# A change to a kernel

A Trainium2 kernel in raw Bass. Each change is traced through the code before it is run; then its result is given, and at the end why.

## The inputs

From the reference program:

~~~python
D_MODEL = 1024
BATCH = 1
SEQ = 256
DEPTH = 2
HEAD_DIM = 64
ROPE_THETA = 10000.0
EPS = 1e-6
Q_BLOCK = 128
A_HEADS = 4
MOBA_BLOCK = 256
MOBA_TOPK = 3
B_HEADS = 8
B_KV_HEADS = 2
WINDOW = 128
C_HEADS = 4
C_HALF = HEAD_DIM // 2
N_BRANCH = 3
D_FF = 2816
CONV_W = 3
A_W = A_HEADS * HEAD_DIM
B_QW = B_HEADS * HEAD_DIM
B_KVW = B_KV_HEADS * HEAD_DIM
C_W = C_HEADS * HEAD_DIM
IN_SIZES = (A_W, A_W, A_W, B_QW, B_KVW, B_KVW, C_W, C_W, C_W, N_BRANCH * D_MODEL)
IN_COLS = sum(IN_SIZES)
SPLIT_POINTS = tuple(np.cumsum(IN_SIZES)[:-1].tolist())
RWKV_HEADS = 8
RWKV_HEAD_DIM = 64
RWKV_WIDTH = RWKV_HEADS * RWKV_HEAD_DIM
DECAY_LORA = 64
AAA_LORA = 64
GATE_LORA = 128
RWKV_GN_EPS = 64e-5
RWKV_COLS = 3 * RWKV_WIDTH + DECAY_LORA + AAA_LORA + GATE_LORA
CONF_WIDTH = 256
CONF_CONV_WIDTH = 31
CONF_COLS = 2 * CONF_WIDTH
SHORT_WIDTH = 256
SHORT_CONV_WIDTH = 3
SHORT_COLS = 3 * SHORT_WIDTH
N_BRANCHES = 3
GATE_COLS = N_BRANCHES * D_MODEL
N_EXPERTS = 8
TOP_K = 2
def setup_inputs(seed=0):
    out = dict(first_inputs(seed))
    for name, value in second_inputs(seed + 1).items():
        if name != "x":
            out[name + "_2"] = value
    return out
def setup_inputs(seed=0):
    import zlib
    import numpy as np
    out = dict(_drawn_inputs(seed))
    spreads = {}
    factors = {'qn_a': 7.883,
     'kn_a': 8.0,
     'qn_b': 8.0,
     'kn_b': 8.0,
     'sinks': 7.046,
     'qn_c': 3.396,
     'kn_c': 3.256,
     'subln': 3.274,
     'conv_b': 4.725,
     'rwkv_w2_2': 8.0,
     'rwkv_a0_2': 5.546,
     'rwkv_k_k_2': 43.535,
     'rwkv_k_a_2': 7.489,
     'rwkv_ln_g_2': 30.483,
     'rwkv_ln_b_2': 29.517,
     'conf_dw_b_2': 5.206,
     'conf_ln_g_2': 21.696,
     'conf_ln_b_2': 23.408}
    for name, (base, spread) in spreads.items():
        noise = np.random.default_rng([zlib.crc32(name.encode()), seed]).standard_normal(out[name].shape)
        drawn = base * np.exp(spread * noise) if base else spread * noise
        out[name] = __import__('jax').numpy.asarray(drawn.astype(out[name].dtype))
    for name, factor in factors.items():
        out[name] = (out[name] * factor).astype(out[name].dtype)
    return out
~~~

## The kernel

This version passes the check below. Parts that the changes do not touch are left out, as marked.

~~~python
from contextlib import ExitStack
import numpy as np
import concourse.bass as bass
from concourse import mybir
F32 = mybir.dt.float32
F32R = mybir.dt.float32r
ALU = mybir.AluOpType
ACT = mybir.ActivationFunctionType
AX = mybir.AxisListType
P = 128
SEQ = 256
TB = SEQ // P
D = 1024
KT = D // P
# ... lines 15 to 20 left out
HD = 64
# ... lines 22 to 61 left out
BRANCHES = {"b1": [(c, b) for c in range(4) for b in (0, 1)] + [(c, 2) for c in range(4)],
# ... lines 63 to 66 left out
        self.at = [i % early if i < turnover else (i - turnover) % late for i in range(FFN)]
# ... lines 68 to 90 left out
        self.at, self.size = {}, 0
    def add(self, name, width):
        self.at[name] = (self.size, width)
# ... lines 94 to 101 left out
                        ("conf_b", 2), ("conf_g", 2), ("conf_lb", 2), ("short_dw", 6), ("lora", 512), ("g2", 512)):
            n.add(f"{name}{l}", w)
    n.add("router", KT * N_EXP)
    return n
def const_names():
# ... lines 107 to 113 stand in the diff
CST = const_names()
class Steps:
    def __init__(self, sem, known, where):
        self.sem, self.known, self.where = sem, known, where
        self.now, self.steps, self.kind, self.start = 0, {}, "once", 0
    def done(self, *key):
        self.now += 1
        self.steps[key] = (self.kind, self.now - self.start)
        return self.sem, 1
# ... lines 123 to 129 left out
    def of(self, *key):
        return self.sem, self._value(*(self.steps.get(key) or self.known.get(key, ("once", 1))))
# ... lines 132 to 146 left out
def emit(nc, known, stream, par_d, cst_d, rows_d, x_d, out_d, n_stages):
    ctx = ExitStack()
    with ctx:
        def sb(name, width):
            return ctx.enter_context(nc.sbuf_tensor(name, [P, -(-width // 8) * 8], F32))[:, 0:width]
# ... lines 152 to 168 left out
        Z = sb("Z", 21504)
        z_at = nc.sbuf_base - 4 * 21504
        def rounded(name, at, width, base=None):
# ... lines 172 to 187 left out
        banks = [ctx.enter_context(nc.psum_tensor(f"bank{i}", [P, 512], F32))[:, :] for i in range(8)]
# ... lines 189 to 191 left out
        def ct(name, i=0, n=None):
            a, w = CST.at[name]
            return cst[:, a + i:a + (w if n is None else i + n)]
# ... lines 195 to 202 left out
        T = steps("matmul_done")
        A = steps("scalar_done")
        V = steps("vector_done")
        G = steps("pool_done")
# ... lines 207 to 215 left out
        block = ctx.enter_context(nc.Block())
# ... lines 217 to 307 left out
        wide = Z[:, o + 5760:o + 5760 + 2 * D].rearrange("p (b n) -> p b n", b=TB)
# ... lines 309 to 329 left out
        rkv = Z[:, 0:3584].rearrange("p (t n) -> p t n", n=SEQ)
        r_, k_, v_ = rkv[:, 0:4, :], rkv[:, 4:8, :], rkv[:, 8:12, :]
        wa, pg = rkv[:, 12, :], rkv[:, 13, :]
        conf = Z[:, 3584:4608].rearrange("p (t n) -> p t n", n=SEQ)
        short = Z[:, 4608:6144].rearrange("p (t n) -> p t n", n=SEQ)
        a_ = Z[:, 6144:7168].rearrange("p (t n) -> p t n", n=SEQ)
# ... lines 336 to 346 stand in the diff
        stmp = Z[:, 20992:21504]
        ctmp = yk[:, 4:6, :]
        lnx = Z[:, 13440:15488].rearrange("p (b n) -> p b n", b=TB)
        t0 = Z[:, 12288:13312].rearrange("p (t n) -> p t n", n=SEQ)
        t1 = Z[:, 13312:14336].rearrange("p (t n) -> p t n", n=SEQ)
        t2 = Z[:, 14336:15360].rearrange("p (t n) -> p t n", n=SEQ)
        t3 = Z[:, 15360:16384].rearrange("p (t n) -> p t n", n=SEQ)
        kk = Z[:, 16384:17408].rearrange("p (t n) -> p t n", n=SEQ)
        aa = Z[:, 17408:18432].rearrange("p (t n) -> p t n", n=SEQ)
        ep = Z[:, 18432:19456].rearrange("p (t n) -> p t n", n=SEQ)
        def flat(v):
            return v.rearrange("p a b -> p (a b)")
        def halves(v):
            return v.rearrange("p (b n) -> p b n", n=SEQ)
        def grow(v, shape, axis):
            return v.unsqueeze(axis).broadcast_to(shape)
# ... lines 363 to 366 left out
        def _(sp):
# ... lines 368 to 375 left out
            for u in range(n_main):
                if HOME[u] in HOME[:u]:
                    user = max(w for w in range(u) if HOME[w] == HOME[u])
                    split = any(f <= user < f + FFN for f in ffn_starts)
                    sp.wait_ge(*(V.of("lo", user) if split else T.of("unit", user)))
# ... lines 381 to 425 left out
            if n_stages >= 3:
                sp.wait_ge(*G.of("final"))
            sp.wait_ge(s_out, 32)
        @block.tensor
        def _(pe):
# ... lines 431 to 436 left out
                        t = nc.tensor.transpose(turn_bank(k)[:, at:at + P], src[:, tb, k * P:(k + 1) * P], ct("ident"))
# ... lines 438 to 446 left out
            def rows(src, w, first, last, key):
# ... lines 448 to 489 left out
            def project(l, blk, splits, u0, last_ready):
# ... lines 491 to 494 left out
                for n, (c, b) in enumerate(BRANCHES[blk]):
                    bank = banks[4 + n % 4]
# ... lines 497 to 521 left out
            def block1(l):
# ... lines 523 to 537 left out
                for kind, n in SCHED:
# ... lines 539 to 554 left out
                            r = nc.tensor.transpose(banks[3][:, tb * P:(tb + 1) * P], msk[:, 0, tb * P:(tb + 1) * P], ct("ident"))
# ... lines 556 to 572 left out
                            r = nc.tensor.transpose(banks[2][:, i * P:(i + 1) * P], prob[:, n % 3, cols3(i)], ct("ident"))
                        r.then_inc(*T.done("turnp", l, n))
                    elif kind == "value" and JOBS[n][0] != "c0":
# ... lines 576 to 579 left out
                        dst = banks[3][ob:ob + HD, 0:SEQ]
# ... lines 581 to 596 left out
                for (kind, j), n in FFN_UNIT.items():
# ... lines 598 to 607 left out
                    r.then_inc(*T.done("unit", u))
# ... lines 609 to 617 left out
            def swiglu():
                for (kind, j), n in FFN_UNIT.items():
# ... lines 620 to 629 left out
                    r.then_inc(*T.done("unit", u))
                    T.same(("dense_" + kind, j), ("unit", u))
                T.same(("rows", "f2", 0, 1), ("unit", u))
            def rwkv(l, fill, conformer):
# ... lines 634 to 649 left out
                for x, src, ready in ((2, v_, V.of("shift", l, 5)), (0, b_, V.of("bn", l)), (1, k_, V.of("kt", l))):
                    pe.wait_ge(*ready)
                    for tb in range(TB):
                        if n >= 2:
                            pe.wait_ge(*A.of("tm", l, n - 2))
                        elif n == 0:
                            pe.wait_ge(*V.of("kkms", l))
                        for t in range(4):
                            r = tc.transpose(banks[2 + n % 2][:, t * P:(t + 1) * P], src[:, t, tb * P:(tb + 1) * P],
                                             ct("ident"))
                        r.then_inc(*T.done("tm", l, n))
# ... lines 661 to 663 left out
                for tb in range(TB):
                    for t in range(4):
                        r = mm(banks[0][:, tb * 8 + 2 * t:tb * 8 + 2 * t + 2], t0[:, t, tb * P:(tb + 1) * P],
                               ct("heads2"), start=True, stop=True)
                r.then_inc(*T.done("bonus", l))
                pe.wait_ge(*V.of("bonus", l))
                pe.wait_ge(*V.of("rt", l))
# ... lines 671 to 717 stand in the diff
                            conformer(lv - 2)
                        if p == 0 or lv != 2:
                            fill(LEVEL_FILL)
                    for cc in range(2):
                        c = 2 * p + cc
                        ch = slice(64 * cc, 64 * cc + 64)
                        tc_ = slice(c * 64, c * 64 + 64)
                        if c == 0 or cc == 0:
                            pe.wait_ge(*V.of("inv", l, p, 4, 0))
                            pe.wait_ge(*V.of("inv", l, p, 4, 1))
                        if c:
                            pe.wait_ge(*V.of("state", l, c - 1))
                            pe.wait_ge(*A.of("o", l, c - 1))
                        for t in range(4):
                            dst = banks[0][ch, t * P:(t + 1) * P]
# ... lines 733 to 746 stand in the diff
                            dst, two = banks[3][:, t * P:(t + 1) * P], slice(t * P, (t + 1) * P)
                            mm(dst, tm[ch, 0, p, two], us[ch, two], start=True, stop=False)
                            r = mm(dst, tm[ch, 1, p, two], tm[ch, 2, p, two], start=False, stop=True)
                        r.then_inc(*T.done("s", l, c))
                        for t in range(4):
                            dst = banks[2][ch, t * P:(t + 1) * P]
                            if c:
# ... lines 754 to 761 stand in the diff
                    r = mm(banks[tb], pg[:, tb * P:(tb + 1) * P], pr(f"g2{l}", 0, 512), start=True, stop=True)
                r.then_inc(*T.done("outgate", l))
            def mixer(l, u0):
                ready = [V.of("x_out", "f1", DEPTH - 1, tb) if l == 0 else V.of("x2", 0, tb) for tb in range(TB)]
                turn_wide(xr, "b2", l, ready)
                def half(n, c):
# ... lines 768 to 773 left out
                    if c:
                        r.then_inc(*T.done("unit", u))
                for n in range(7):
# ... lines 777 to 782 left out
                    features_split(banks[4 + n % 4], (part(mix_hi, n), slot_lo(u0 + n)), (x_hi, x_lo),
                                   ready=None if n else lambda k: V.of("x_lo", "b2", l, k)).then_inc(*T.done("unit", u0 + n))
                fill = Filler(half, lambda n: None)
                def conformer(step):
                    bank = banks[4 + fill.next_unit() % 4]
# ... lines 788 to 821 left out
            if n_stages == 4:
# ... lines 823 to 836 left out
                mm(banks[1][:, 16:24], ct("ones"), sel[:, 1, 0:8], start=False, stop=True).then_inc(*T.done("places"))
# ... lines 838 to 914 left out
                                r = nc.tensor.transpose(banks[7][:, tb * P:(tb + 1) * P], pickw[:, tb, :], ct("ident"))
# ... lines 916 to 934 left out
        def _(sc):
# ... lines 936 to 963 left out
            def block1(l):
# ... lines 965 to 979 left out
                def unit(n):
                    u = u0 + n
                    bank = banks[4 + n % 2]
# ... lines 983 to 1053 left out
                def evacuate(kind, j):
                    if kind == "down":
                        return
                    dst, c0 = (cg, 0) if kind == "gate" else (cv, 22)
# ... lines 1058 to 1061 left out
                    if j == 0:
                        sc.wait_ge(*T.of("unit", u0 + N_IN1 + N_PROJ + N_OUT - 1))
                    for c in range(2):
                        ch = c0 + 2 * j + c
# ... lines 1066 to 1068 left out
                    if kind == "up":
                        sc.wait_ge(*V.of("conv", "gate", l, j))
                        act_(act[:, j % 2, :], flat(cg[:, j % 2, :, :]), ACT.Silu).then_inc(*A.done("silu1", l, j))
# ... lines 1072 to 1086 left out
            def mixer(l, u0):
                def split(n):
                    sc.wait_ge(*loaded(u0 + n))
                    if n >= SPLIT:
                        sc.wait_ge(*T.of("unit", u0 + n - SPLIT))
                    act_(part(mix_hi, n), slot(u0 + n), ACT.Copy).then_inc(*A.done("hi", u0 + n))
                if l == 0:
                    sc.wait_ge(*T.of("unit", MIX2_0 - 1))
# ... lines 1095 to 1099 left out
                def unit(n):
                    u = u0 + n
                    bank = banks[4 + n % 4]
                    bv = bank.rearrange("p (b n) -> p b n", b=2)
                    sc.wait_ge(*T.of("unit", u))
                    if n == 0 and l:
                        sc.wait_ge(*T.of("unit", FFN_0 + FFN - 1))
# ... lines 1107 to 1114 left out
                    elif n < 12:
                        dst = conf[:, 0:2, :] if n == 7 else short[:, 2 * (n - 9):2 * (n - 9) + 2, :]
                        act_(dst, bv, ACT.Copy).then_inc(*A.done("in2", l, n))
# ... lines 1118 to 1128 left out
                for x, dst, bias in ((0, t0, f"w0{l}"), (1, aa, f"a0{l}")):
                    sc.wait_ge(*T.of("lora", l, x))
                    for t in range(4):
                        act_(dst[:, t, :], banks[2 * x + t // 2][:, (t % 2) * SEQ:(t % 2 + 1) * SEQ], ACT.Sigmoid,
                             bias=pr(bias, t)).then_inc(*A.done("sig" if x == 0 else "aa", l))
                for t in range(4):
                    act_(t3[:, t, :], k_[:, t, :], ACT.Square, scale=pr(f"k_k{l}", t)).then_inc(*A.done("kksq", l))
                fill(START_FILL[0])
                sc.wait_ge(*V.of("kkms", l))
                act_(flat(t3), flat(t3), ACT.Sqrt).then_inc(*A.done("kknorm", l))
                sc.wait_ge(*V.of("cum", l))
                act_(flat(ep), flat(t1), ACT.Exp, scale=-KAPPA).then_inc(*A.done("ep", l))
                sc.wait_ge(*G.of("cumex", l))
                act_(flat(t2), flat(t2), ACT.Exp, scale=-KAPPA).then_inc(*A.done("ex", l))
                sc.wait_ge(*A.of("ep", l))
                act_(flat(t1), flat(t1), ACT.Exp, scale=KAPPA).then_inc(*A.done("en", l))
                fill(START_FILL[1])
                for n, x in enumerate((2, 2, 0, 0, 1, 1)):
                    sc.wait_ge(*T.of("tm", l, n))
                    act_(tm[:, x, n % 2, :], banks[2 + n % 2], ACT.Copy).then_inc(*A.done("tm", l, n))
# ... lines 1149 to 1159 stand in the diff
                        if p and lv == 3:
                            sc.wait_ge(*T.of("confvar", l))
                            act_(stmp[:, 0:SEQ], banks[4 + fill.next_unit() % 4][:, SEQ:2 * SEQ], ACT.Sqrt, bias=sm("ln_eps", 1))\
                                .then_inc(*A.done("confrms", l))
                        if p == 0 or lv != 2:
                            fill(LEVEL_FILL)
                    for cc in range(2):
                        c = 2 * p + cc
                        ch = slice(64 * cc, 64 * cc + 64)
                        sc.wait_ge(*T.of("x", l, c))
                        act_(xs[ch, :], banks[0][ch, :], ACT.Copy).then_inc(*A.done("xs", l, c))
                        fill(CHUNK_FILL)
                        sc.wait_ge(*T.of("o", l, c))
                        act_(rwo[ch, p, :], banks[2][ch, :], ACT.Copy).then_inc(*A.done("o", l, c))
# ... lines 1174 to 1195 left out
            if n_stages == 4:
                mixer(1, MIX2_1)
                for i in range(2):
                    sc.wait_ge(*moe_loaded(i, 0))
                    act_(moe_part(w_hi, i), moe_slot(i), ACT.Copy).then_inc(*A.done("first_hi", i))
# ... lines 1201 to 1204 left out
                for i in range(2):
                    sc.wait_ge(*T.of("gather0", i))
                    act_(flat(xe_hi[:, 4 * i:4 * i + 4, :]), banks[2 + i], ACT.Copy).then_inc(*A.done("xe0", i))
                def y_high(half, key):
                    act_(y_hi[:, half * 512:(half + 1) * 512], banks[half], ACT.Copy, scale=sm("slot_weight", 1)).then_inc(*key)
                def turn(n, peeled):
                    where["turn"] = n
                    order = moe_order()
                    def hT(j):
# ... lines 1214 to 1218 left out
                        act_(hT_hi[:, j % 2, :], banks[6][:, 0:256], ACT.Copy).then_inc(*A.done("hT", j))
                    for half in range(2):
                        if peeled:
                            act_(y_hi[:, half:half + 1], ct("ones", 0, 1), ACT.Copy).then_inc(*A.done("y", half))
# ... lines 1223 to 1226 left out
                    for i in range(2, FFN + 2):
# ... lines 1228 to 1234 left out
                        act_(moe_part(w_hi, at), moe_slot(at), ACT.Copy).then_inc(*A.done("moe_hi", at))
# ... lines 1236 to 1250 left out
                        if (kind, j) == ("down", FJ - 3):
                            for x in range(2):
                                sc.wait_ge(*T.of("gather", x))
                                act_(flat(xe_hi[:, 4 * x:4 * x + 4, :]), banks[2 + x], ACT.Copy).then_inc(*A.done("xe", x))
# ... lines 1255 to 1268 left out
        def _(ve):
            v = nc.vector
            def own():
                ve.wait_ge(*V.last())
# ... lines 1273 to 1328 left out
            def merge(blk, l):
                first = BRANCHES[blk][0][1]
# ... lines 1331 to 1343 left out
            def block1(l):
# ... lines 1345 to 1398 left out
                for kind, n in SCHED:
# ... lines 1400 to 1410 left out
                    if kind == "score":
                        mask = ct("window" if br == "b" else "causal")
# ... lines 1413 to 1459 left out
                def evacuate(kind, j):
                    if kind == "down":
                        return
                    dst, c0 = (cg, 0) if kind == "gate" else (cv, 22)
                    ve.wait_ge(*A.of("tap2", kind, l, j))
                    bank = banks[4 + 2 * (j % 2) + (kind == "up")]
# ... lines 1466 to 1473 left out
                    if kind == "up":
                        ve.wait_ge(*A.of("silu1", l, j))
                        h = flat(hid[:, j % 2, :, :])
                        v.tensor_tensor(h, act[:, j % 2, :], flat(cv[:, j % 2, :, :]), ALU.mult).then_inc(*V.done("h"))
# ... lines 1478 to 1491 left out
            def layer_norm(tag, l, out_key, ready, add):
# ... lines 1493 to 1509 left out
                def scale(tb):
                    ve.wait_ge(*G.of("lnrstd", tag, l, tb))
# ... lines 1512 to 1525 left out
            def mixer(l, u0):
# ... lines 1527 to 1529 left out
                            .then_inc(*V.done("omu", i))
                        v.tensor_scalar(sm(f"oka{i}", 4), pr(f"k_a{i}", 0, 4), -1.0, 1.0, ALU.mult, ALU.add)\
                            .then_inc(*V.done("oka", i))
                def split(n):
# ... lines 1534 to 1542 stand in the diff
                split(1)
                for n in range(7):
                    if n + 2 < 7:
                        split(n + 2)
                    ve.wait_ge(*A.of("unshift", l, n))
# ... lines 1548 to 1553 left out
                for t in range(4):
                    v.tensor_scalar(kk[:, t, :], k_[:, t, :], pr(f"k_k{l}", t), None, ALU.mult).then_inc(*V.done("kkr", l))
                ve.wait_ge(*A.of("sig", l))
                for t in range(4):
                    v.tensor_tensor_scan(t1[:, t, :], ct("reset"), t0[:, t, :], 0.0, ALU.mult, ALU.add)\
# ... lines 1559 to 1564 left out
                v.reciprocal(flat(t3), flat(t3)).then_inc(*V.done("kkrn", l))
                own()
                v.tensor_tensor(flat(kk), flat(kk), flat(t3), ALU.mult).then_inc(*V.done("kk", l))
                own()
                ve.wait_ge(*A.of("ex", l))
                v.tensor_tensor(flat(a_), flat(kk), flat(t2), ALU.mult).then_inc(*V.done("at", l))
                v.tensor_tensor(flat(kk), flat(kk), flat(aa), ALU.mult).then_inc(*V.done("ka", l))
# ... lines 1572 to 1580 left out
                v.tensor_tensor(flat(k_), flat(k_), flat(kk), ALU.mult).then_inc(*V.done("k2", l))
                own()
                ve.wait_ge(*G.of("cumex", l))
# ... lines 1584 to 1587 left out
                v.tensor_tensor(flat(k_), flat(k_), flat(t1), ALU.mult).then_inc(*V.done("kt", l))
                v.tensor_tensor(flat(r_), flat(r_), flat(ep), ALU.mult).then_inc(*V.done("rt", l))
# ... lines 1590 to 1621 left out
                def group_norm_start(tb):
# ... lines 1623 to 1628 left out
                    v.tensor_scalar(mean, mean, 1.0 / HD, None, ALU.mult).then_inc(*V.done("gmean", l))
                    own()
                    v.tensor_tensor(og, og, grow(mean, [P, 8, HD], 2), ALU.subtract).then_inc(*V.done("gcent", l))
# ... lines 1632 to 1636 left out
                    v.tensor_scalar(var, mean, 1.0 / HD, GN_EPS, ALU.mult, ALU.add).then_inc(*V.done("gms", l, tb))
                    ve.wait_ge(*T.of("o", l, 2 * tb + 1))
                    tmv = heads_of(tm[:, 2, :, :], tb)
                    v.tensor_tensor(tmv, tmv, grow(bonus, [P, 8, HD], 2), ALU.mult).then_inc(*V.done("bv", l))
                def group_norm_end(tb):
                    o, og = rwo[:, tb, :], heads_of(rwo, tb)
                    ve.wait_ge(*G.of("grstd", l, tb))
# ... lines 1644 to 1647 left out
                    v.tensor_tensor(o, o, group_rows[:, 0:512], ALU.mult).then_inc(*V.done("gg", l))
# ... lines 1649 to 1651 left out
                    v.tensor_tensor(o, o, tm[:, 2, tb, :], ALU.add).then_inc(*V.done("gbonus", l))
                    own()
                def short_conv():
# ... lines 1655 to 1661 left out
                    for lag in (1, 2):
                        for i in range(2):
                            d = short[:, 4 + i, lag:SEQ]
                            v.scalar_tensor_tensor(out=d, in0=short[:, 2 + i, 0:SEQ - lag],
                                                   scalar=pr(f"short_dw{l}", 3 * i + 2 - lag), in1=d, op0=ALU.mult,
# ... lines 1667 to 1696 stand in the diff
                            if p and lv < 2:
                                conf_some(2)
                        if p == 1:
                            if lv == 0:
                                group_norm_start(0)
                            if lv == 1:
                                conf_some(99)
                                group_norm_end(0)
                            if lv == 2:
                                ve.wait_ge(*T.of("confmean", l))
                                v.tensor_tensor(ctmp, ctmp, grow(conf_bank[:, 0:SEQ], [P, 2, SEQ], 1), ALU.subtract)\
                                    .then_inc(*V.done("confcent", l))
                                short_conv()
                            if lv == 3:
# ... lines 1711 to 1716 left out
                    for cc in range(2):
                        c = 2 * p + cc
                        ch = slice(64 * cc, 64 * cc + 64)
                        ve.wait_ge(*T.of("u", l, c))
                        v.tensor_copy(us[ch, :], banks[1][ch, :]).then_inc(*V.done("us", l, c))
                        ve.wait_ge(*T.of("s", l, c))
                        if c:
                            v.tensor_tensor(stmp, flat(state), banks[3], ALU.add).then_inc(*V.done("stmp", l, c))
# ... lines 1725 to 1727 left out
                        for t in range(4):
                            v.scalar_tensor_tensor(out=state[:, t, :], in0=src[:, t * P:(t + 1) * P],
                                                   scalar=ends[:, t, c:c + 1], in1=ct("ones64"), op0=ALU.mult,
                                                   op1=ALU.mult).then_inc(*V.done("state", l, c))
# ... lines 1732 to 1751 left out
            if n_stages == 4:
# ... lines 1753 to 1762 left out
                lv = lg.rearrange("p (b e) -> p b e", b=TB)
                v.tensor_reduce(sm("negtop", 2), lv, AX.X, ALU.max, negate=True).then_inc(*V.done("negtop"))
                for tb in range(TB):
# ... lines 1766 to 1771 left out
                    v.tensor_tensor(eq_, eq_, ct("tie"), ALU.mult).then_inc(*V.done("tie"))
# ... lines 1773 to 1804 left out
                        v.tensor_scalar(dst[:, tb, :], ct("slots"), tables[:, 48:96][:, at], which[:, at],
                                        ALU.is_equal, ALU.mult).then_inc(*V.done(key))
# ... lines 1807 to 1827 left out
                v.tensor_tensor(which, mine, grow(ct("slots", 0, 8), [P, MORE, 8], 1), ALU.mult).then_inc(*V.done("which"))
# ... lines 1829 to 1867 left out
                                    v.tensor_copy(y_lo[:, half:half + 1], ct("ones", 0, 1)).then_inc(*V.done("y", half))
# ... lines 1869 to 1921 left out
        def _(po):
            g = nc.gpsimd
            def own():
                po.wait_ge(*G.last())
# ... lines 1926 to 1928 left out
            def rms(tag, l):
                for tb in range(TB):
                    po.wait_ge(*V.of("rms", tag, l, tb))
                    power(sm("rstd", 2)[:, tb:tb + 1], sm("ms", 2)[:, tb:tb + 1], G.done("rstd", tag, l, tb))
            def block1(l):
                rms("b1", l)
                def roped(i):
# ... lines 1936 to 1938 left out
                    po.wait_ge(*T.of("rotated", l, i))
                    g.tensor_tensor(halves(q), halves(q), grow(ct("cos" + dim), [P, m, SEQ], 1), ALU.mult).then_inc(*G.done("cosq", l, i))
                    own()
                    po.wait_ge(*V.of("rotsin", l, i))
                    g.tensor_tensor(q, q, rot[:, i % 2, 0:w], ALU.add).then_inc(*G.done("roped", l, i))
# ... lines 1944 to 1946 left out
            def ln(tag, l, key):
                for tb in range(TB):
                    po.wait_ge(*V.of("lnvar", tag, l, tb))
                    power(sm("rstd", 2)[:, tb:tb + 1], sm("ms", 2)[:, tb:tb + 1], G.done("lnrstd", tag, l, tb))
                po.wait_ge(*V.of(key, l, TB - 1))
# ... lines 1952 to 1957 left out
            def mixer(l, u0):
                def group_rstd(tb):
                    po.wait_ge(*V.of("gms", l, tb))
                    var = sm("gvar", 16)[:, 8 * tb:8 * tb + 8]
                    power(var, var, G.done("grstd", l, tb))
                po.wait_ge(*V.of("cum", l))
                g.tensor_tensor(flat(t2), flat(t1), flat(t0), ALU.subtract).then_inc(*G.done("cumex", l))
                for p in range(TB):
# ... lines 1966 to 1980 stand in the diff
                    for lv in range(5):
                        for gg in range(2):
# ... lines 1983 to 1990 stand in the diff
                ln("ln1", l, "x1")
                load_norm_rows(l, 1)
            g.memset(mh, -0.5).then_inc(*G.done("minus_half"))
            g.dma_start(norm_rows, rows_d[0, 0:2 * D].partition_broadcast(P)).then_inc(s_norm_rows, 16)
# ... lines 1995 to 1998 left out
            if n_stages >= 3:
                mixer(0, MIX2_0)
                po.wait_ge(*V.of("gb", 0))
# ... lines 2002 to 2010 left out
def constants():
# ... lines 2012 to 2017 left out
    c["mean256"] = np.full((P, P), 1.0 / 256, f)
    for dim in (64, 32):
        half = dim // 2
        rot = np.zeros((P, P), f)
# ... lines 2022 to 2027 left out
        inv = (f(1.0) / np.power(f(10000.0), np.arange(0, dim, 2, dtype=f) / f(dim))).astype(f)
        ang = np.arange(SEQ, dtype=f)[None, :] * inv[np.arange(P) % half][:, None]
        c[f"cos{dim}"] = np.cos(ang).astype(f)
        c[f"sin{dim}"] = np.sin(ang).astype(f)
    causal = np.where(j <= i, 0.0, -BIG).astype(f)
    c["causal"] = np.concatenate([causal, np.zeros((P, P), f), causal], 1)
# ... lines 2034 to 2047 stand in the diff
    c["tie"] = np.tile((g < e).astype(f).reshape(1, 64), (P, 1))
    return pack(CST, c)
def pack(names, arrays):
    out = np.zeros((P, names.size), np.float32)
    for name, (a, w) in names.at.items():
# ... lines 2053 to 2058 left out
def paired_units(gate, up):
    pair = np.concatenate([u.reshape(KT, P, -1, 256).transpose(2, 1, 0, 3) for u in (gate, up)], 3)
    return pair.reshape(FJ, P, 2, UNIT).transpose(0, 2, 1, 3)
# ... lines 2062 to 2064 left out
def lay_out(x):
    stream, par = np.empty((N_UNITS, P, UNIT), np.float32), {}
    at = [0]
# ... lines 2068 to 2074 left out
    def put_expert(gate, up, down):
        pair, down = paired_units(gate, up), rows_units(down)
# ... lines 2077 to 2118 left out
    rows = np.stack([np.concatenate([x[n][l] for n in ("ln1_g_2", "ln1_b_2", "ln2_g_2", "ln2_b_2", "rwkv_ln_g_2",
# ... lines 2120 to 2136 left out
~~~

## The check

Each version is built for the chip and then run in the instruction-level simulator with its race detector on. The run must end, and the outputs must be finite and agree with the reference within bounds. A version can fail by a data race, a semaphore race, a deadlock, NaN or inf, wrong values, a read of memory that it has not written, or a refusal by the build. The simulator fills memory that was never written with NaN and refuses most reads of bytes that still belong to an earlier tile. The race detector takes semaphore waits and drains, with what follows from them, as order. Queue order serves between TensorE's matmuls and transposes, except in the row-tile case below; on another engine it does not order a compute instruction's write after an earlier compute instruction's read, whatever the distance. It also counts as data races, when nothing orders them, two engines on one PSUM bank and 32-partition quadrant, reads included; two matmuls from different row tiles of one tiling mode into one bank and quadrant; and two Pool instructions in which different Q7 cores both read or both write the same 16 partitions, the cores being counted from each operand's start partition. A wait on an engine's compute instruction covers its earlier compute instructions. Most reads of SBUF or PSUM bytes last written under another tensor's name are refused, padding included.

## Change 1, to the kernel above

~~~diff
--- before.py
+++ after.py
@@ -107,7 +107,7 @@
     n = Names()
     for name, w in (("ident", 128), ("ones64", 128), ("ones32", 128), ("rot64", 128), ("rot32", 128), ("mean256", 128),
                     ("causal", 384), ("window", 384), ("cos64", 256), ("sin64", 256), ("cos32", 256), ("sin32", 256),
-                    ("chunk2", 256), ("earlier", 128), ("slots", 128), ("ones", 128), ("first", 128), ("levels", 6 * 128), ("heads2", 2), ("reset", 256), ("tie", 64)):
+                    ("chunk", 128), ("earlier", 128), ("slots", 128), ("ones", 128), ("first", 64), ("near", 64), ("levels", 5 * 128), ("unit", 64), ("heads2", 2), ("reset", 256), ("tie", 64)):
         n.add(name, w)
     return n
 PAR = param_names()
@@ -336,11 +336,17 @@
         b_ = Z[:, 7168:8192].rearrange("p (t n) -> p t n", n=SEQ)
         tm = Z[:, 8192:11264].rearrange("p (x b n) -> p x b n", x=3, b=TB)
         rwo = Z[:, 11264:12288].rearrange("p (b n) -> p b n", b=TB)
-        gram = Z[:, 12288:16384].rearrange("p (h n) -> p h n", h=8)
-        inv = Z[:, 16384:17408].rearrange("p (h n) -> p h n", h=8)
-        tri = v_.rearrange("p t n -> p (t n)").rearrange("p (h n) -> p h n", h=8)
+        gram = Z[:, 12288:14336].rearrange("p (h n) -> p h n", h=8)
+        inv_wide = Z[:, 14336:15360].rearrange("p (h n) -> p h n", h=8)
+        lev_wide = Z[:, 15360:16384].rearrange("p (h n) -> p h n", h=8)
+        inv = Z[:, 16384:16896].rearrange("p (h n) -> p h n", h=8)
+        lev = Z[:, 16896:17408].rearrange("p (h n) -> p h n", h=8)
+        tri = v_.rearrange("p t n -> p (t n)")[:, 0:512].rearrange("p (h n) -> p h n", h=8)
         off = Z[:, 17408:18432].rearrange("p (h n) -> p h n", h=8)
-        lev = Z[:, 18432:19456].rearrange("p (h n) -> p h n", h=8)
+        r_and_a = Z[:, 0:12288].rearrange("p (x n) -> p x n", x=2)
+        BR, BA, KR, KA = (slice(64 * i, 64 * i + 64) for i in range(4))
+        def blocks(wide, hs):
+            return [(wide[64 * c:64 * c + 64, hs, 64 * c:64 * c + 64], slice(64 * c, 64 * c + 64)) for c in range(2)]
         xs = Z[:, 19456:19968]
         us = Z[:, 19968:20480]
         state = Z[:, 20480:20992].rearrange("p (t n) -> p t n", n=P)
@@ -671,47 +677,56 @@
                 pe.wait_ge(*V.of("at", l))
                 pe.wait_ge(*A.of("tm", l, 5))
                 for p in range(TB):
-                    cols = slice(p * P, (p + 1) * P)
-                    for h in range(8):
-                        bs, t = slice(64 * (h % 2), 64 * (h % 2) + 64), h // 2
-                        if h >= 2:
-                            pe.wait_ge(*V.of("gram", l, p, h - 2))
-                        elif p:
-                            pe.wait_ge(*A.of("o", l, 1) if h == 0 else V.of("state", l, 1))
-                            pe.wait_ge(*V.of("us", l, 1))
-                        bank = banks[h % 2]
-                        mm(bank[:, 0:128], b_[bs, t, cols], a_[bs, t, cols], start=True, stop=True)
-                        mm(bank[:, 128:256], b_[bs, t, cols], r_[bs, t, cols], start=True, stop=True)
-                        mm(bank[:, 256:384], k_[bs, t, cols], a_[bs, t, cols], start=True, stop=True)
-                        mm(bank[:, 384:512], k_[bs, t, cols], r_[bs, t, cols], start=True, stop=True)\
-                            .then_inc(*T.done("gram", l, p, h))
-                        r = mm(banks[2 + h % 2][:, t * P:(t + 1) * P], a_[bs, t, cols], b_[bs, t, cols],
-                               start=True, stop=True)
-                        if h >= 6:
-                            r.then_inc(*T.done("m", l, p, h % 2))
+                    if p:
+                        pe.wait_ge(*A.of("o", l, 1))
+                        pe.wait_ge(*V.of("state", l, 1))
+                        pe.wait_ge(*V.of("us", l, 1))
+                    def quarters():
+                        for c in range(2):
+                            for odd in range(2):
+                                yield c, odd, slice(64 * c, 64 * c + 64), slice(64 * odd, 64 * odd + 64)
+                    for t in range(4):
+                        for wi, w in enumerate((b_, k_)):
+                            for c, odd, ch, bs in quarters():
+                                at = p * P + 64 * c
+                                r = mm(banks[2 * (t // 2) + odd][ch, (t % 2) * SEQ + wi * P:(t % 2) * SEQ + (wi + 1) * P],
+                                       w[bs, t, at:at + 64], r_and_a[bs, :, t * SEQ + at:t * SEQ + at + 64], start=True, stop=True)
+                                if t % 2 and wi and c:
+                                    r.then_inc(*T.done("gram", l, p, t // 2, odd))
+                    for odd in range(2):
+                        pe.wait_ge(*V.of("gram", l, p, 0, odd))
+                    for t in range(4):
+                        for c, odd, ch, bs in quarters():
+                            at = p * P + 64 * c
+                            r = mm(banks[odd][ch, t * 64:t * 64 + 64], a_[bs, t, at:at + 64], b_[bs, t, at:at + 64],
+                                   start=True, stop=True)
+                            if t == 3 and c:
+                                r.then_inc(*T.done("m", l, p, odd))
                     fill(GRAM_FILL)
                     for lv in range(5):
                         for g in range(2):
                             hs = range(4 * g, 4 * g + 4)
                             if lv == 0:
                                 pe.wait_ge(*G.of("first", l, p, g))
-                                pe.wait_ge(*V.of("gram", l, p, 7))
+                                pe.wait_ge(*V.of("gram", l, p, 1, 1))
+                                pe.wait_ge(*A.of("inv_wide", l, p, g))
                             else:
                                 pe.wait_ge(*V.of("inv", l, p, lv - 1, g))
                             pe.wait_ge(*G.of("off", l, p, lv, g))
                             for h in hs:
-                                r = mm(banks[2 * g][:, (h % 4) * P:(h % 4 + 1) * P], off[:, h, :], tri[:, h, :],
+                                r = mm(banks[2 * g][:, (h % 4) * 64:(h % 4 + 1) * 64], off[:, h, :], tri[:, h, :],
                                        start=True, stop=True)
                             r.then_inc(*T.done("lev", l, p, lv, g))
                         for g in range(2):
                             hs = range(4 * g, 4 * g + 4)
-                            pe.wait_ge(*A.of("lev", l, p, lv, g))
                             if lv < 4:
+                                pe.wait_ge(*A.of("lev", l, p, lv, g))
                                 for h in hs:
-                                    mm(banks[2 * g + 1][:, (h % 4) * P:(h % 4 + 1) * P], inv[:, h, :], lev[:, h, :],
+                                    mm(banks[2 * g + 1][:, (h % 4) * 64:(h % 4 + 1) * 64], inv_wide[:, h, :], lev[:, h, :],
                                        start=True, stop=True)
+                            pe.wait_ge(*A.of("lev_wide", l, p, lv, g))
                             for h in hs:
-                                r = mm(banks[2 * g][:, (h % 4) * P:(h % 4 + 1) * P], lev[:, h, :], inv[:, h, :],
+                                r = mm(banks[2 * g][:, (h % 4) * 64:(h % 4 + 1) * 64], lev_wide[:, h, :], inv[:, h, :],
                                        start=True, stop=True)
                             r.then_inc(*T.done("inv", l, p, lv, g))
                         if p and lv in (2, 3):
@@ -733,14 +748,14 @@
                             if c:
                                 mm(dst, a_[:, t, tc_], state[:, t, :], start=True, stop=False)
                             for x in range(2):
-                                r = mm(dst[:, x * HD:(x + 1) * HD], gram[:, 4 * x + t, 256 + 64 * cc:320 + 64 * cc],
-                                       tm[:, 2, p, t * P + x * HD:t * P + (x + 1) * HD], start=(c == 0), stop=(c == 0 or x == 1))
+                                r = mm(dst[:, x * HD:(x + 1) * HD], gram[ch, 4 * x + t, KA],
+                                       tm[ch, 2, p, t * P + x * HD:t * P + (x + 1) * HD], start=(c == 0), stop=(c == 0 or x == 1))
                         r.then_inc(*T.done("x", l, c))
                         fill(CHUNK_FILL)
                         pe.wait_ge(*A.of("xs", l, c))
                         for h in range(8):
-                            r = mm(banks[1][ch, h * 64:h * 64 + 64], inv[:, 4 * (h % 2) + h // 2, ch],
-                                   xs[:, h * 64:h * 64 + 64], start=True, stop=True)
+                            r = mm(banks[1][ch, h * 64:h * 64 + 64], inv[ch, 4 * (h % 2) + h // 2, :],
+                                   xs[ch, h * 64:h * 64 + 64], start=True, stop=True)
                         r.then_inc(*T.done("u", l, c))
                         pe.wait_ge(*V.of("us", l, c))
                         for t in range(4):
@@ -754,8 +769,8 @@
                                 mm(dst, r_[:, t, tc_], state[:, t, :], start=True, stop=False)
                             for x in range(2):
                                 d, hv = dst[:, x * HD:(x + 1) * HD], slice(t * P + x * HD, t * P + (x + 1) * HD)
-                                mm(d, gram[:, 4 * x + t, 128 + 64 * cc:192 + 64 * cc], us[:, hv], start=(c == 0), stop=False)
-                                r = mm(d, gram[:, 4 * x + t, 384 + 64 * cc:448 + 64 * cc], tm[:, 2, p, hv],
+                                mm(d, gram[ch, 4 * x + t, BR], us[ch, hv], start=(c == 0), stop=False)
+                                r = mm(d, gram[ch, 4 * x + t, KR], tm[ch, 2, p, hv],
                                        start=False, stop=(c == 0 or x == 1))
                         r.then_inc(*T.done("o", l, c))
                 for tb in range(TB):
@@ -1149,11 +1164,19 @@
                 fill(START_FILL[2])
                 for p in range(TB):
                     fill(GRAM_FILL)
+                    for g in range(2):
+                        sc.wait_ge(*G.of("first", l, p, g))
+                        for block, rows in blocks(inv_wide, slice(4 * g, 4 * g + 4)):
+                            act_(block, inv[rows, 4 * g:4 * g + 4, :], ACT.Copy).then_inc(*A.done("inv_wide", l, p, g))
                     for lv in range(5):
                         for g in range(2):
+                            hs = slice(4 * g, 4 * g + 4)
+                            got = banks[2 * g][:, 0:256].rearrange("p (h n) -> p h n", h=4)
                             sc.wait_ge(*T.of("lev", l, p, lv, g))
-                            act_(flat(lev[:, 4 * g:4 * g + 4, :]), banks[2 * g], ACT.Copy)\
-                                .then_inc(*A.done("lev", l, p, lv, g))
+                            if lv < 4:
+                                act_(lev[:, hs, :], got, ACT.Copy).then_inc(*A.done("lev", l, p, lv, g))
+                            for block, rows in blocks(lev_wide, hs):
+                                act_(block, got[rows], ACT.Copy).then_inc(*A.done("lev_wide", l, p, lv, g))
                         if p and lv == 2:
                             sc.wait_ge(*V.of("confcent", l))
                             act_(conf[:, 0:2, :], ctmp, ACT.Square).then_inc(*A.done("confsq", l))
@@ -1534,9 +1557,6 @@
                     u = u0 + n
                     ve.wait_ge(*A.of("hi", u))
                     v.tensor_tensor(slot_lo(u), slot(u), part(mix_hi, n).bitcast(F32), ALU.subtract).then_inc(*V.done("lo", u))
-                own()
-                for buf in (xs, us):
-                    v.memset(buf, 0.0).then_inc(*V.done("zeroed"))
                 split(0)
                 x_lo_out("b2", l, None)
                 xT_out("b2", l, None)
@@ -1667,30 +1687,36 @@
                                                    op1=ALU.add).then_inc(*V.done("shortc", l))
                         own()
                     v.tensor_tensor(yk[:, 6:8, :], short[:, 0:2, :], short[:, 4:6, :], ALU.mult).then_inc(*V.done("shorty", l))
+                for wide in (inv_wide, lev_wide):
+                    v.memset(flat(wide), 0.0).then_inc(*V.done("zeroed", l))
                 for p in range(TB):
-                    for h in range(8):
-                        ve.wait_ge(*T.of("gram", l, p, h))
-                        if h == 0 and p:
-                            ve.wait_ge(*T.of("o", l, 1))
-                        v.tensor_tensor(gram[:, 4 * (h % 2) + h // 2, :].rearrange("p (a n) -> p a n", a=2),
-                                        banks[h % 2].rearrange("p (a n) -> p a n", a=2),
-                                        grow(ct("chunk2"), [P, 2, 256], 1), ALU.mult)\
-                            .then_inc(*V.done("gram", l, p, h))
-                        if h >= 6:
-                            g = h % 2
-                            ve.wait_ge(*T.of("m", l, p, g))
-                            if p == 0 and g == 0:
-                                ve.wait_ge(*A.of("tm", l, 1))
-                            v.tensor_tensor(tri[:, 4 * g:4 * g + 4, :], banks[2 + g].rearrange("p (h n) -> p h n", h=4),
-                                            grow(ct("first"), [P, 4, P], 1), ALU.mult).then_inc(*V.done("first", l, p, g))
+                    for pair in range(2):
+                        for odd in range(2):
+                            ve.wait_ge(*T.of("gram", l, p, pair, odd))
+                            if p:
+                                ve.wait_ge(*T.of("o", l, 1))
+                            at = 4 * odd + 2 * pair
+                            v.tensor_tensor(gram[:, at:at + 2, :].rearrange("p h (w n) -> p (h w) n", w=2),
+                                            banks[2 * pair + odd].rearrange("p (q n) -> p q n", q=4),
+                                            grow(ct("chunk"), [P, 4, P], 1), ALU.mult).then_inc(*V.done("gram", l, p, pair, odd))
+                    for g in range(2):
+                        ve.wait_ge(*T.of("m", l, p, g))
+                        if p == 0 and g == 0:
+                            ve.wait_ge(*A.of("tm", l, 1))
+                        v.tensor_tensor(tri[:, 4 * g:4 * g + 4, :], banks[g][:, 0:256].rearrange("p (h n) -> p h n", h=4),
+                                        grow(ct("first"), [P, 4, 64], 1), ALU.mult).then_inc(*V.done("first", l, p, g))
                     for lv in range(5):
                         for g in range(2):
                             ve.wait_ge(*T.of("inv", l, p, lv, g))
                             hs = slice(4 * g, 4 * g + 4)
                             if lv < 4:
-                                v.tensor_tensor(flat(tri[:, hs, :]), flat(tri[:, hs, :]), banks[2 * g + 1],
+                                v.tensor_tensor(flat(tri[:, hs, :]), flat(tri[:, hs, :]), banks[2 * g + 1][:, 0:256],
                                                 ALU.add).then_inc(*V.done("tri", l, p, lv, g))
-                            v.tensor_tensor(flat(inv[:, hs, :]), flat(inv[:, hs, :]), banks[2 * g],
+                                more = banks[2 * g][:, 0:256].rearrange("p (h n) -> p h n", h=4)
+                                for block, rows in blocks(inv_wide, hs):
+                                    v.tensor_tensor(block, inv[rows, hs, :], more[rows], ALU.add)\
+                                        .then_inc(*V.done("inv_wide", l, p, lv, g))
+                            v.tensor_tensor(flat(inv[:, hs, :]), flat(inv[:, hs, :]), banks[2 * g][:, 0:256],
                                             ALU.add).then_inc(*V.done("inv", l, p, lv, g))
                             if p == 0 and lv >= 1:
                                 conf_some(3)
@@ -1966,15 +1992,15 @@
                     for gg in range(2):
                         hs = slice(4 * gg, 4 * gg + 4)
                         po.wait_ge(*V.of("first", l, p, gg))
-                        po.wait_ge(*V.of("gram", l, p, 6 + gg))
+                        po.wait_ge(*V.of("gram", l, p, 1, gg))
                         if p:
                             po.wait_ge(*T.of("o", l, 1))
                         else:
                             po.wait_ge(*V.of("bonus", l))
                             po.wait_ge(*V.of("ends", l))
-                        ident4 = grow(ct("ident"), [P, 4, P], 1)
+                        ident4 = grow(ct("unit"), [P, 4, 64], 1)
                         g.tensor_tensor(tri[:, hs, :], tri[:, hs, :], ident4, ALU.add).then_inc(*G.done("tri1", l, p, gg))
-                        g.tensor_tensor(inv[:, hs, :], gram[:, hs, 0:P], grow(ct("levels", 0, P), [P, 4, P], 1), ALU.mult)\
+                        g.tensor_tensor(inv[:, hs, :], gram[:, hs, BA], grow(ct("near"), [P, 4, 64], 1), ALU.mult)\
                             .then_inc(*G.done("inv1", l, p, gg))
                         own()
                         g.tensor_tensor(inv[:, hs, :], inv[:, hs, :], ident4, ALU.add).then_inc(*G.done("first", l, p, gg))
@@ -1983,8 +2009,10 @@
                             hs = slice(4 * gg, 4 * gg + 4)
                             if lv:
                                 po.wait_ge(*T.of("lev", l, p, lv - 1, gg))
-                            g.tensor_tensor(off[:, hs, :], gram[:, hs, 0:P],
-                                            grow(ct("levels", (lv + 1) * P, P), [P, 4, P], 1), ALU.mult).then_inc(*G.done("off", l, p, lv, gg))
+                            mask = ct("levels", lv * P, P).rearrange("p (c n) -> p c n", c=2)
+                            g.tensor_tensor(off[:, hs, :].rearrange("p h (c n) -> p h c n", c=2),
+                                            grow(gram[:, hs, BA], [P, 4, 2, 64], 2), grow(mask, [P, 4, 2, 64], 1), ALU.mult)\
+                                .then_inc(*G.done("off", l, p, lv, gg))
                         if p and lv == 1:
                             group_rstd(0)
                 group_rstd(1)
@@ -2034,14 +2062,17 @@
     c["window"] = np.concatenate([causal, np.where(j > i, 0.0, -BIG).astype(f), causal], 1)
     same = i // CHUNK == j // CHUNK
     strict, upto = (same & (i < j)).astype(f), (same & (i <= j)).astype(f)
-    c["chunk2"] = np.concatenate([strict, upto], 1)
+    c["chunk"] = np.concatenate([upto[:, 0:64] + upto[:, 64:128], strict[:, 0:64] + strict[:, 64:128]], 1)
     c["earlier"] = (i < j).astype(f)
     c["slots"] = j.astype(f)
     c["ones"] = np.ones((P, P), f)
     def level(n, lo, hi):
         return ((lo // (2 * n) == hi // (2 * n)) & (lo % (2 * n) < n) & (hi % (2 * n) >= n)).astype(f)
-    c["first"] = level(1, j, i)
-    c["levels"] = np.concatenate([level(n, i, j) for n in (1, 2, 4, 8, 16, 32)], 1)
+    narrow = lambda m: m[:, 0:64] + m[:, 64:128]
+    c["first"] = narrow(level(1, j, i))
+    c["near"] = narrow(level(1, i, j))
+    c["levels"] = np.concatenate([level(n, i, j) for n in (2, 4, 8, 16, 32)], 1)
+    c["unit"] = narrow((i == j).astype(f))
     c["heads2"] = (i[:, 0:2] // 64 == j[:, 0:2]).astype(f)
     c["reset"] = np.tile((np.arange(SEQ) % CHUNK != 0).astype(f), (P, 1))
     e, g = np.meshgrid(np.arange(8), np.arange(8), indexing="ij")
~~~

### Trace

1. Hunks in order.
   - Constants: `chunk2` becomes `chunk` (128), `first` is 64 wide, `near` and `unit` are new, `levels` holds five.
   - Z layout: `gram` 12288:14336, `inv_wide` 14336:15360, `lev_wide` 15360:16384, `inv` 16384:16896, `lev` 16896:17408, `tri` 512 wide. `r_and_a` is a view.
   - TensorE: gram as 64x64 tiles in banks 0-3, m in banks 0-1, the five levels, then x, u and o on `ch` rows.
   - ScalarE: fills `inv_wide`, `lev` and `lev_wide`.
   - VectorE: the `xs`/`us` memsets and one `own()` go. Two memsets, paired gram evacuation and `inv_wide` adds come in.
   - Pool: narrow `inv`, wide `off`.
   - Host constants are folded to match.

2. Views. `r_and_a` splits 12288 columns into 2 x 6144, so x=0 starts at `r_` (0) and x=1 at `a_` (6144). A moving operand `r_and_a[bs, :, t*SEQ+at : +64]` is [64, 2, 64], giving 128 output columns, r then a. With b first and k second, each head gets BR, BA, KR, KA, matching the slices. At p=1, c=1, t=3 the columns are 768+192 to 1024, inside 1024.

3. Gram banks. For t=0,1 the bank is `odd`, and for t=2,3 it is 2+`odd`; columns are (t%2)*256 + wi*128, at most 512. Row tile 64*odd is constant in a bank, so no two row tiles share a bank and quadrant here. Could old contents still be read? At p=0 the waits on `V.of("bonus")` and `A.of("tm", l, 5)` precede. At p=1, `A.of("o", l, 1)`, `V.of("state", l, 1)` and `V.of("us", l, 1)` cover banks 0 (xs precedes o on ScalarE), 2, 3 and 1.

4. Evacuation. `gram(l,p,0,0)` is incremented at t=1, k, c=1, odd=0. The Trainium skill's TensorE page has matmuls complete in order, so bank 0 is complete. VectorE writes heads at=4*odd+2*pair, i.e. index 4*odd+t, the index of the readers. Mask `chunk` is upto then strict, repeated over four quarters (t, w), agreeing with r then a. The m matmuls reuse banks 0 and 1 only after `V.of("gram", l, p, 0, odd)`, while VectorE is left with banks 2 and 3. `first` reads columns 0:256 after `T.of("m", l, p, g)`. The p=1 gram overwrite waits on `T.of("o", l, 1)`, which follows all TensorE reads and, through lev, Pool's `off` reads.

5. Who writes the new wide buffers? The memsets cover both before the p loop. They sit on old t2 and t3, last read visibly by the `at` and `kk` products; `own()` calls follow both (the one after `k2`, for instance). ScalarE's t2 and t3 writes were waited on through `ex` and the norm chain. Some lines between are left out. ScalarE's first block copy waits `G.of("first")`, which follows `V.of("gram", ...)`, later than the memsets. The off-diagonal zeros are never overwritten, so p=1 keeps them; layer 1 clears them anew.

6. Level algebra. `off` is [128,128] block diagonal, because `level` is zero across 64-blocks. At lv=0 it uses n=2, at lv=4 n=32; `near` supplies n=1. off.T @ tri is then stacked 64-wide blocks. `inv_wide` with `lev`, and `lev_wide` with `inv`, give inv.T @ lev and lev.T @ inv per chunk. Output columns run to 256, which every reader uses.

7. Level ordering. At lv=0 TensorE waits `first`, gram (1,1), `A.of("inv_wide")` and `off`. Bank 1 (m, odd=1) is written only after the g=1 wait on `first`. ScalarE reads bank 2g, while TensorE writes 2g+1 after `A.of("lev")`; bank 2g is rewritten after the last `lev_wide` increment. At lv=4 `lev` is neither written nor waited on. VectorE updates `inv_wide` after `T.of("inv")`, and the next level waits for the final `inv` increment, covering tri and both block adds. The next lev write waits for the next T lev, behind its previous readers.

8. A tight neighbour: the block adds read `inv[rows, hs, :]` and `more[rows]`; the following VectorE instruction writes `inv[:, hs, :]` in place with no `own()`. Is that a race? The stated rule says queue order does not order a write after an earlier read there. Against it, in the unchanged part `v.tensor_tensor(flat(a_), flat(kk), flat(t2), ...)` is followed directly by an in-place write of `flat(kk)`, with no wait between, in a version stated to pass. That pair has the same form: a reader, then an in-place instruction on the bytes that reads them first itself. ScalarE does wait on `A.of("ep")` before its in-place t1 write. The evidence conflicts and the risk stays open; physically, VectorE's strict FIFO, and its per-op drain, which the Trainium skill's VectorE page describes, favour intact values.

9. x, u and o. `xs[ch]` and `us[ch]` are written whole before use, so the dropped zero memsets are not read. `s` already used `us[ch]`. In bank 0, for c>0, a 128-row state matmul is followed by a 64-row one on the same quadrants: two tiling modes, not two row tiles of one mode. Chunks alternate quadrants 0-1 and 2-3 in step with row tile 0 and 64. KA, BR and KR pair with the right operands.

10. Removed `own()` in the mixer: it stood before the memsets. `split(0)` waits `A.of("hi")`; the helpers are left out, so whether they need it is not visible.

11. Pool. The off operands are [P,4,2,64] with a broadcast of BA and of the mask, all from partition 0, so the cores agree. `inv` falls on old `kk` and waits `bonus`/`ends` at p=0, `T.of("o", l, 1)` at p=1. Pool reuses `off` after T lev.

12. Deadlock: gram depends only on earlier work; m on VectorE's first two; ScalarE's new wait on `first` depends on m, issued before TensorE's fill. No cycle appears.

13. Weighing: values, bank order and initial writes trace through. The riskiest new access is the write of `inv` behind the block reads; the `kk` pair in the passing code is the closest line for it, leaving real doubt of a data race. The forecast is a pass, with B as the alternative.

Verdict before the run: it passes the check (chance of passing: 60 in 100).

### Result

The version failed with a data race.

~~~text
RaceCondition: Single-core race (core 0)
WRITE(Z) without proper synchronization with prior op READ(Z) which is DVE instruction #949, but this WRITE is only synchronized with DVE instructions through #947.
Prior Instruction I-16996 : DVE TensorTensor out=[dt.float32@Z_set+14336:[[21504, 64], [128, 4], [1, 64]]] in=[dt.float32@Z_set+16384:[[21504, 64], [1, 256]], dt.float32@bank0_set:[[512, 64], [1, 256]]] op=AluOpType.add  update:S[vector_done]++1
Current Instruction I-16998 : DVE TensorTensor out=[dt.float32@Z_set+16384:[[21504, 128], [1, 256]]] in=[dt.float32@Z_set+16384:[[21504, 128], [1, 256]], dt.float32@bank0_set:[[512, 128], [1, 256]]] op=AluOpType.add  update:S[vector_done]++1
~~~

## Trying a fix

Step 8 found it: I-16996, VectorE #949, reads Z+16384 (`inv`) on 64 partitions for the `inv_wide` add. I-16998 overwrites it in place, ordered only through #947. The repair needs a wait between them covering both block reads.

~~~diff
--- before.py
+++ after.py
@@ -1717,4 +1717,5 @@
                                     v.tensor_tensor(block, inv[rows, hs, :], more[rows], ALU.add)\
                                         .then_inc(*V.done("inv_wide", l, p, lv, g))
+                            own()
                             v.tensor_tensor(flat(inv[:, hs, :]), flat(inv[:, hs, :]), banks[2 * g][:, 0:256],
                                             ALU.add).then_inc(*V.done("inv", l, p, lv, g))
~~~

`own()` waits on VectorE's latest increment, which at levels with `lv < 4` belongs to the second block add, so both reads of `inv` are ordered before its in-place write at each of those levels. No count changes and no other engine is awaited, so no cycle arises. What remains is a fault hidden behind this one: the 64-row matmuls that accumulate after 128-row state matmuls, the removed `own()` at layer 1, or the values. A pass is likelier. Chance of passing: 79 in 100.

The patched version passed the check.

The run confirms that one `own()` before the full `inv` write removes the reported race, and that the check finds no second fault; the patched version was not run on a chip. That `V.last()` names the second block add rests on left-out lines. The patch cures the fault and keeps the whole change.

## Why change 1 failed

The deciding rule is the check's: outside TensorE, queue order does not order a compute instruction's write after an earlier compute instruction's read. Before the change, the `inv` add had no VectorE reader of `inv` just before it, and the wait on `T.of("inv", l, p, lv, g)` was enough.

On a chip (not run), the VectorE page's "held" model makes the c=1 block and then the full write start only when earlier ones have finished, since start quadrants go 0, 2, 0. Only the checker objects, as far as that model holds.

The trace in hindsight. Step 8 found the exact pair and quoted the rule, then left it open: "The evidence conflicts and the risk stays open", and step 13 forecast a pass. It let the passing `flat(a_)`/`flat(kk)` pair outweigh the stated rule in the forecast, though step 13 kept "real doubt of a data race". That pair reads and rewrites one identical full range; here a 64-partition read meets a 128-partition write. The printed code does not show why the `kk` pair went unreported, so it could not serve as clearance. The patched version leaves that pair as it was and passes.

Under the stated rule, an in-place instruction's own read of the bytes is no wait for another instruction's read. The stated check rule, the missing `own()`, and `sc.wait_ge(*A.of("ep", l))` before ScalarE's own in-place `t1` write already pointed to a data race.

Step 8's general appeal to FIFO and drain also missed the better chip argument, the held start quadrants, which in any case does not satisfy the checker.

To carry over. When a change leaves a read of some bytes followed, at whatever distance, by a write of them on the same engine, TensorE aside, look for a semaphore wait or a drain that orders the write after the read, directly or through what follows from it; a similar unflagged pair elsewhere does not replace the check's stated rule.
